# Memory cross-attention projections (mem0 and mem1) moved to the single-half PSUM path, with Q and V drained by the scalar engine

A Trainium2 kernel in raw Bass, reviewed for correctness before it was run.

## The reference

~~~python
import math
import jax, jax.numpy as jnp
from jax import lax
import numpy as np
D_MODEL = 1024
BATCH = 1
SEQ = 256
DEPTH = 1
MIX_WIDTH = D_MODEL
FNET_WIDTH = MIX_WIDTH // 2
FNET_GROUPS = 4
FNET_GROUP_DIM = FNET_WIDTH // FNET_GROUPS
HEAD_DIM = 64
N_Q_HEADS = (MIX_WIDTH - FNET_WIDTH) // HEAD_DIM
N_KV_HEADS = 2
GQA_GROUP = N_Q_HEADS // N_KV_HEADS
ATTN_WIDTH = N_Q_HEADS * HEAD_DIM
KV_WIDTH = N_KV_HEADS * HEAD_DIM
IN_WIDTH = FNET_WIDTH + ATTN_WIDTH + 2 * KV_WIDTH
D_FF = 2752
GRID_W = 64
AXIS_DIM = HEAD_DIM // 2
ROPE_THETA = 10000.0
Q_BLOCK = 128
EPS = 1e-6
def rms_norm(x, g):
    xf = x.astype(jnp.float32)
    y = xf * lax.rsqrt(jnp.mean(xf * xf, axis=-1, keepdims=True) + EPS)
    return (y * g.astype(jnp.float32)).astype(x.dtype)
def swiglu(h, w_gate, w_up, w_down):
    return (jax.nn.silu(h @ w_gate) * (h @ w_up)) @ w_down
def axial_rope_tables(seq):
    rows = seq // GRID_W
    row_idx = jnp.repeat(jnp.arange(rows, dtype=jnp.float32), GRID_W)
    col_idx = jnp.tile(jnp.arange(GRID_W, dtype=jnp.float32), rows)
    inv_freq = ROPE_THETA ** (-jnp.arange(0, AXIS_DIM, 2, dtype=jnp.float32) / AXIS_DIM)
    ang_r = row_idx[:, None] * inv_freq[None, :]
    ang_c = col_idx[:, None] * inv_freq[None, :]
    return jnp.cos(ang_r), jnp.sin(ang_r), jnp.cos(ang_c), jnp.sin(ang_c)
def rotate(x, cos, sin):
    half = x.shape[-1] // 2
    x1, x2 = x[..., :half], x[..., half:]
    c = cos[None, :, None, :].astype(x.dtype)
    s = sin[None, :, None, :].astype(x.dtype)
    return jnp.concatenate([x1 * c - x2 * s, x1 * s + x2 * c], axis=-1)
def apply_axial_rope(x, tables):
    cr, sr, cc, sc = tables
    return jnp.concatenate([rotate(x[..., :AXIS_DIM], cr, sr),
                            rotate(x[..., AXIS_DIM:], cc, sc)], axis=-1)
def fourier_mixer(hf, fnet_w, fnet_b):
    b, s, _ = hf.shape
    g = hf.reshape(b, s, FNET_GROUPS, FNET_GROUP_DIM).astype(jnp.float32)
    mixed = jnp.real(jnp.fft.fft2(g, axes=(1, 3), norm="ortho")).astype(hf.dtype)
    out = jnp.einsum('bsgc,gcd->bsgd', mixed, fnet_w) + fnet_b[None, None]
    return out.reshape(b, s, FNET_WIDTH)
def gqa_attention(q, k, v, q_norm, k_norm):
    b, s, _ = q.shape
    q = rms_norm(q.reshape(b, s, N_Q_HEADS, HEAD_DIM), q_norm)
    k = rms_norm(k.reshape(b, s, N_KV_HEADS, HEAD_DIM), k_norm)
    v = v.reshape(b, s, N_KV_HEADS, HEAD_DIM)
    tables = axial_rope_tables(s)
    q = apply_axial_rope(q, tables)
    k = apply_axial_rope(k, tables)
    scale = 1.0 / math.sqrt(HEAD_DIM)
    n_blocks = s // Q_BLOCK
    qb = q.reshape(b, n_blocks, Q_BLOCK, N_KV_HEADS, GQA_GROUP, HEAD_DIM)
    qb = jnp.moveaxis(qb, 1, 0)
    def attend_block(q_blk):
        scores = jnp.einsum('bqhgd,bkhd->bhgqk', q_blk, k).astype(jnp.float32) * scale
        p = jax.nn.softmax(scores, axis=-1).astype(v.dtype)
        return jnp.einsum('bhgqk,bkhd->bqhgd', p, v)
    o = lax.map(attend_block, qb)
    o = jnp.moveaxis(o, 0, 1)
    return o.reshape(b, s, ATTN_WIDTH)
def first_inputs(seed: int = 0) -> dict:
    key = jax.random.key(seed)
    ks = jax.random.split(key, 20)
    D, F = D_MODEL, D_FF
    nrm = lambda k, shape, fan_in: jax.random.normal(k, shape, jnp.float32) * fan_in ** -0.5
    gain = lambda k, n: 1.0 + 0.05 * jax.random.normal(k, (n,), jnp.float32)
    return {
        "x": jax.random.normal(ks[0], (BATCH, SEQ, D), jnp.float32),
        "ffn1_norm": gain(ks[1], D),
        "ffn1_w_gate": nrm(ks[2], (D, F), D),
        "ffn1_w_up": nrm(ks[3], (D, F), D),
        "ffn1_w_down": nrm(ks[4], (F, D), F),
        "mix_norm": gain(ks[5], D),
        "w_in": nrm(ks[6], (D, IN_WIDTH), D),
        "fnet_w": nrm(ks[7], (FNET_GROUPS, FNET_GROUP_DIM, FNET_GROUP_DIM), FNET_GROUP_DIM),
        "fnet_b": 0.02 * jax.random.normal(ks[8], (FNET_GROUPS, FNET_GROUP_DIM), jnp.float32),
        "q_norm": gain(ks[9], HEAD_DIM),
        "k_norm": gain(ks[10], HEAD_DIM),
        "w_out": nrm(ks[11], (MIX_WIDTH, D), MIX_WIDTH),
        "ffn2_norm": gain(ks[12], D),
        "ffn2_w_gate": nrm(ks[13], (D, F), D),
        "ffn2_w_up": nrm(ks[14], (D, F), D),
        "ffn2_w_down": nrm(ks[15], (F, D), F),
        "final_norm": gain(ks[16], D),
    }
def first_block(x, ffn1_norm, ffn1_w_gate, ffn1_w_up, ffn1_w_down, mix_norm, w_in,
              fnet_w, fnet_b, q_norm, k_norm, w_out, ffn2_norm, ffn2_w_gate,
              ffn2_w_up, ffn2_w_down, final_norm):
    for _ in range(DEPTH):
        x = x + 0.5 * swiglu(rms_norm(x, ffn1_norm), ffn1_w_gate, ffn1_w_up, ffn1_w_down)
        h = rms_norm(x, mix_norm)
        u = h @ w_in
        o0 = FNET_WIDTH
        o1 = o0 + ATTN_WIDTH
        o2 = o1 + KV_WIDTH
        f_out = fourier_mixer(u[..., :o0], fnet_w, fnet_b)
        a_out = gqa_attention(u[..., o0:o1], u[..., o1:o2], u[..., o2:], q_norm, k_norm)
        x = x + jnp.concatenate([f_out, a_out], axis=-1) @ w_out
        x = x + 0.5 * swiglu(rms_norm(x, ffn2_norm), ffn2_w_gate, ffn2_w_up, ffn2_w_down)
    return rms_norm(x, final_norm)
DEPTH_2 = 2
N_A = DEPTH_2 // 2
N_B = DEPTH_2 - N_A
CONV_W = 3
N_HEADS = 8
HEAD_DIM_2 = D_MODEL // N_HEADS
BLOCK = 256
TOPK = 3
Q_CHUNK = 32
ROT_DIM = HEAD_DIM_2 // 4
ROPE_THETA_2 = 500000.0
MEM_LEN = 256
MEM_HEADS = 4
MEM_HEAD_DIM = D_MODEL // MEM_HEADS
D_FF_2 = ((8 * D_MODEL + 3 * 256 - 1) // (3 * 256)) * 256
def rms_norm_2(x, g):
    x32 = x.astype(jnp.float32)
    y = x32 * lax.rsqrt(jnp.mean(x32 * x32, axis=-1, keepdims=True) + EPS)
    return (y * g.astype(jnp.float32)).astype(x.dtype)
def rope_cos_sin(positions):
    inv_freq = ROPE_THETA_2 ** (-jnp.arange(0, ROT_DIM, 2, dtype=jnp.float32) / ROT_DIM)
    ang = positions.astype(jnp.float32)[..., None] * inv_freq
    return jnp.cos(ang)[:, :, None, :], jnp.sin(ang)[:, :, None, :]
def apply_partial_rope(x, cos, sin):
    xr = x[..., :ROT_DIM].astype(jnp.float32)
    x1, x2 = xr[..., : ROT_DIM // 2], xr[..., ROT_DIM // 2:]
    rot = jnp.concatenate([x1 * cos - x2 * sin, x2 * cos + x1 * sin], axis=-1)
    return jnp.concatenate([rot.astype(x.dtype), x[..., ROT_DIM:]], axis=-1)
def short_conv_mixer(h, w_in, w_conv, w_out):
    b_gate, c_gate, u = jnp.split(h @ w_in, 3, axis=-1)
    z = c_gate * u
    conv = lax.conv_general_dilated(
        z, w_conv[:, None, :].astype(z.dtype), window_strides=(1,),
        padding=[(CONV_W - 1, 0)], dimension_numbers=("NWC", "WIO", "NWC"),
        feature_group_count=D_MODEL)
    return (b_gate * conv) @ w_out
def mem_cross_attention(h, mem_n, w_q, w_kv, w_o):
    bsz, seq, _ = h.shape
    q = (h @ w_q).reshape(bsz, seq, MEM_HEADS, MEM_HEAD_DIM)
    k, v = jnp.split(mem_n @ w_kv, 2, axis=-1)
    k = k.reshape(bsz, -1, MEM_HEADS, MEM_HEAD_DIM)
    v = v.reshape(bsz, -1, MEM_HEADS, MEM_HEAD_DIM)
    s = jnp.einsum("bshd,bmhd->bhsm", q, k).astype(jnp.float32) * (MEM_HEAD_DIM ** -0.5)
    p = jax.nn.softmax(s, axis=-1).astype(v.dtype)
    o = jnp.einsum("bhsm,bmhd->bshd", p, v).reshape(bsz, seq, D_MODEL)
    return o @ w_o
def swiglu_2(h, w_gu, w_down):
    g, u = jnp.split(h @ w_gu, 2, axis=-1)
    return (jax.nn.silu(g) * u) @ w_down
def shared_kv(x, kv_norm, w_kv, cos, sin):
    bsz, seq, _ = x.shape
    n_blocks = -(-seq // BLOCK)
    pad = n_blocks * BLOCK - seq
    k, v = jnp.split(rms_norm_2(x, kv_norm) @ w_kv, 2, axis=-1)
    k = apply_partial_rope(k.reshape(bsz, seq, N_HEADS, HEAD_DIM_2), cos, sin)
    v = v.reshape(bsz, seq, N_HEADS, HEAD_DIM_2)
    k = jnp.pad(k, ((0, 0), (0, pad), (0, 0), (0, 0)))
    v = jnp.pad(v, ((0, 0), (0, pad), (0, 0), (0, 0)))
    k_blk = k.transpose(0, 2, 1, 3).reshape(bsz, N_HEADS, n_blocks, BLOCK, HEAD_DIM_2)
    v_blk = v.transpose(0, 2, 1, 3).reshape(bsz, N_HEADS, n_blocks, BLOCK, HEAD_DIM_2)
    k_mean = jnp.mean(k_blk.astype(jnp.float32), axis=3)
    return k_blk, v_blk, k_mean
def moba_attention(h, w_q, w_o, cos, sin, k_blk, v_blk, k_mean):
    bsz, seq, _ = h.shape
    n_blocks = k_blk.shape[2]
    k_sel = min(TOPK, n_blocks)
    n_chunks = seq // Q_CHUNK
    scale = HEAD_DIM_2 ** -0.5
    q = apply_partial_rope((h @ w_q).reshape(bsz, seq, N_HEADS, HEAD_DIM_2), cos, sin)
    q_chunks = q.transpose(0, 2, 1, 3).reshape(bsz, N_HEADS, n_chunks, Q_CHUNK, HEAD_DIM_2)
    q_chunks = q_chunks.transpose(2, 0, 1, 3, 4)
    bi = jnp.arange(bsz)[:, None, None, None]
    hi = jnp.arange(N_HEADS)[None, :, None, None]
    def chunk_fn(args):
        c, q_c = args
        qpos = c * Q_CHUNK + jnp.arange(Q_CHUNK)
        qb = (c * Q_CHUNK) // BLOCK
        gate = jnp.einsum("bhqd,bhnd->bhqn", q_c.astype(jnp.float32), k_mean)
        past = jnp.arange(n_blocks) < qb
        gate = jnp.where(past[None, None, None, :], gate, -jnp.inf)
        _, idx = lax.top_k(gate, k_sel)
        valid = idx < qb
        kg = k_blk[bi, hi, idx]
        vg = v_blk[bi, hi, idx]
        s_sel = jnp.einsum("bhqd,bhqrkd->bhqrk", q_c, kg).astype(jnp.float32) * scale
        s_sel = jnp.where(valid[..., None], s_sel, -jnp.inf)
        s_sel = s_sel.reshape(bsz, N_HEADS, Q_CHUNK, k_sel * BLOCK)
        k_own = lax.dynamic_index_in_dim(k_blk, qb, axis=2, keepdims=False)
        v_own = lax.dynamic_index_in_dim(v_blk, qb, axis=2, keepdims=False)
        s_own = jnp.einsum("bhqd,bhkd->bhqk", q_c, k_own).astype(jnp.float32) * scale
        kpos = qb * BLOCK + jnp.arange(BLOCK)
        s_own = jnp.where((kpos[None, :] <= qpos[:, None])[None, None], s_own, -jnp.inf)
        p = jax.nn.softmax(jnp.concatenate([s_sel, s_own], axis=-1), axis=-1)
        p_sel = p[..., : k_sel * BLOCK].reshape(bsz, N_HEADS, Q_CHUNK, k_sel, BLOCK)
        p_own = p[..., k_sel * BLOCK:]
        o = jnp.einsum("bhqrk,bhqrkd->bhqd", p_sel.astype(vg.dtype), vg)
        o = o + jnp.einsum("bhqk,bhkd->bhqd", p_own.astype(v_own.dtype), v_own)
        return o
    out = lax.map(chunk_fn, (jnp.arange(n_chunks, dtype=jnp.int32), q_chunks))
    out = out.transpose(1, 0, 3, 2, 4).reshape(bsz, seq, D_MODEL)
    return out @ w_o
def second_inputs(seed: int = 0) -> dict:
    key = jax.random.key(seed)
    ks = jax.random.split(key, 24)
    f32 = jnp.float32
    def w(k, shape, fan_in):
        return jax.random.normal(k, shape, f32) * (fan_in ** -0.5)
    def gain(k, shape):
        return 1.0 + 0.02 * jax.random.normal(k, shape, f32)
    x = jax.random.normal(ks[0], (BATCH, SEQ, D_MODEL), f32)
    mem = jax.random.normal(ks[1], (BATCH, MEM_LEN, D_MODEL), f32)
    offset = jax.random.randint(ks[2], (BATCH, 1), 0, 8192, dtype=jnp.int32)
    positions = offset + jnp.arange(SEQ, dtype=jnp.int32)[None, :]
    return {
        "x": x,
        "mem": mem,
        "positions": positions,
        "norm_mix": gain(ks[3], (DEPTH_2, D_MODEL)),
        "norm_mem": gain(ks[4], (DEPTH_2, D_MODEL)),
        "norm_memkv": gain(ks[5], (DEPTH_2, D_MODEL)),
        "norm_ffn": gain(ks[6], (DEPTH_2, D_MODEL)),
        "norm_final": gain(ks[7], (D_MODEL,)),
        "conv_w_in": w(ks[8], (N_A, D_MODEL, 3 * D_MODEL), D_MODEL),
        "conv_w": w(ks[9], (N_A, CONV_W, D_MODEL), CONV_W),
        "conv_w_out": w(ks[10], (N_A, D_MODEL, D_MODEL), D_MODEL),
        "kv_norm": gain(ks[11], (D_MODEL,)),
        "w_kv": w(ks[12], (D_MODEL, 2 * D_MODEL), D_MODEL),
        "moba_w_q": w(ks[13], (N_B, D_MODEL, D_MODEL), D_MODEL),
        "moba_w_o": w(ks[14], (N_B, D_MODEL, D_MODEL), D_MODEL),
        "mem_w_q": w(ks[15], (DEPTH_2, D_MODEL, D_MODEL), D_MODEL),
        "mem_w_kv": w(ks[16], (DEPTH_2, D_MODEL, 2 * D_MODEL), D_MODEL),
        "mem_w_o": w(ks[17], (DEPTH_2, D_MODEL, D_MODEL), D_MODEL),
        "ffn_w_gu": w(ks[18], (DEPTH_2, D_MODEL, 2 * D_FF_2), D_MODEL),
        "ffn_w_down": w(ks[19], (DEPTH_2, D_FF_2, D_MODEL), D_FF_2),
    }
def second_block(x, mem, positions, norm_mix, norm_mem, norm_memkv, norm_ffn, norm_final,
              conv_w_in, conv_w, conv_w_out, kv_norm, w_kv, moba_w_q, moba_w_o,
              mem_w_q, mem_w_kv, mem_w_o, ffn_w_gu, ffn_w_down):
    cos, sin = rope_cos_sin(positions)
    k_blk = v_blk = k_mean = None
    for l in range(DEPTH_2):
        h = rms_norm_2(x, norm_mix[l])
        if l < N_A:
            x = x + short_conv_mixer(h, conv_w_in[l], conv_w[l], conv_w_out[l])
        else:
            j = l - N_A
            x = x + moba_attention(h, moba_w_q[j], moba_w_o[j], cos, sin, k_blk, v_blk, k_mean)
        x = x + mem_cross_attention(rms_norm_2(x, norm_mem[l]), rms_norm_2(mem, norm_memkv[l]),
                                    mem_w_q[l], mem_w_kv[l], mem_w_o[l])
        x = x + swiglu_2(rms_norm_2(x, norm_ffn[l]), ffn_w_gu[l], ffn_w_down[l])
        if l == N_A - 1:
            k_blk, v_blk, k_mean = shared_kv(x, kv_norm, w_kv, cos, sin)
    return rms_norm_2(x, norm_final)
def setup_inputs(seed=0):
    out = dict(first_inputs(seed))
    for name, value in second_inputs(seed + 1).items():
        if name != "x":
            out[name + "_2"] = value
    return out
def reference(
    x, ffn1_norm, ffn1_w_gate, ffn1_w_up, ffn1_w_down, mix_norm, w_in, fnet_w, fnet_b, q_norm,
    k_norm, w_out, ffn2_norm, ffn2_w_gate, ffn2_w_up, ffn2_w_down, final_norm, mem_2,
    positions_2, norm_mix_2, norm_mem_2, norm_memkv_2, norm_ffn_2, norm_final_2, conv_w_in_2,
    conv_w_2, conv_w_out_2, kv_norm_2, w_kv_2, moba_w_q_2, moba_w_o_2, mem_w_q_2, mem_w_kv_2,
    mem_w_o_2, ffn_w_gu_2, ffn_w_down_2,
):
    x = first_block(
        x, ffn1_norm, ffn1_w_gate, ffn1_w_up, ffn1_w_down, mix_norm, w_in, fnet_w, fnet_b,
        q_norm, k_norm, w_out, ffn2_norm, ffn2_w_gate, ffn2_w_up, ffn2_w_down, final_norm,
    )
    return second_block(
        x, mem_2, positions_2, norm_mix_2, norm_mem_2, norm_memkv_2, norm_ffn_2, norm_final_2,
        conv_w_in_2, conv_w_2, conv_w_out_2, kv_norm_2, w_kv_2, moba_w_q_2, moba_w_o_2,
        mem_w_q_2, mem_w_kv_2, mem_w_o_2, ffn_w_gu_2, ffn_w_down_2,
    )
_drawn_inputs = setup_inputs
def setup_inputs(seed=0):
    import zlib
    import numpy as np
    out = dict(_drawn_inputs(seed))
    spreads = {}
    factors = {'fnet_b': 2.73,
     'q_norm': 8.0,
     'k_norm': 8.0,
     'norm_mem_2': 8.0,
     'norm_memkv_2': 8.0,
     'norm_ffn_2': 3.566,
     'norm_final_2': 2.799,
     'kv_norm_2': 8.0}
    for name, (base, spread) in spreads.items():
        noise = np.random.default_rng([zlib.crc32(name.encode()), seed]).standard_normal(out[name].shape)
        drawn = base * np.exp(spread * noise) if base else spread * noise
        out[name] = __import__('jax').numpy.asarray(drawn.astype(out[name].dtype))
    for name, factor in factors.items():
        out[name] = (out[name] * factor).astype(out[name].dtype)
    return out
~~~

## The kernel before

This version passed the check below.

Parts that the change does not touch are left out, as marked.

~~~python
from contextlib import ExitStack
import numpy as np
import concourse.bass as bass
from concourse import mybir
F32 = mybir.dt.float32
F32R = mybir.dt.float32r
I32 = mybir.dt.int32
ALU = mybir.AluOpType
ACT = mybir.ActivationFunctionType
AX = mybir.AxisListType
P = 128
S = 256
D = 1024
KB = D // P
KP = KB // 2
NT = S // P
TILE = 16
RING = 3
FF = 22
WARM = 12
LAST = 2752 % P
EPS = 1e-6
GQ_DIM, MEM_DIM, MOBA_DIM = 64, 256, 128
GQ_HEADS = 10
MEM0 = [("v", 0), ("q", 0), ("q", 1), ("q", 2), ("q", 3), ("v", 1), ("v", 2), ("v", 3)]
MOBA = [("k", 0), ("k", 1), ("v", 0), ("q", 0), ("q", 1), ("k", 2), ("q", 2), ("v", 1), ("k", 3), ("q", 3), ("v", 2), ("v", 3),
        ("m", 0), ("m", 1)]
MEM1 = [("q", 0), ("q", 1), ("v", 0), ("k", 2), ("q", 2), ("k", 3), ("q", 3), ("v", 1), ("v", 2), ("v", 3)]
GQA = [("k", j) for j in range(KP)]
PARTS = {"gqa": GQA, "mem0": MEM0, "moba": MOBA, "mem1": MEM1}
STREAM = [
    ("gu0", FF), ("down0", FF // 2), ("w_in", 5), ("gqa", len(GQA)), ("w_out", KP),
    ("gu1", FF), ("down1", FF // 2), ("conv_in", 12), ("conv_out", KP),
    ("mem0", len(MEM0)), ("mem_o0", KP), ("gu2", FF), ("down2", FF // 2),
    ("moba", len(MOBA)), ("moba_o", KP), ("mem1", len(MEM1)), ("mem_o1", KP), ("gu3", FF), ("down3", FF // 2),
]
ADDS = ["down0", "w_out", "down1", "conv_out", "mem_o0", "down2", "moba_o", "mem_o1", "down3"]
ADD = {n: i for i, n in enumerate(ADDS)}
DOWNS = {n: i for i, n in enumerate(a for a in ADDS if a.startswith("down"))}
FIRST, COUNT = {}, {}
_t = 0
for _name, _n in STREAM:
    FIRST[_name], COUNT[_name] = _t, _n
    _t += _n
TILES = _t
DOWN_HALVES = [(d, i) for d in range(2) for i in range(FF // 2)]
A, B, C, DD = range(4)
PAIRS = [
    ("gu0", [A, B, C] * 7 + [A]), ("down0", [B, C, DD, A]),
    ("w_in", [B, C, A, B, A]), ("gqa", [A, B, A, B]), ("w_out", [A, B, A, B]),
    ("gu1", [A, C, B] * 7 + [A]), ("down1", [C, B, DD, A]),
    ("conv_in", [C, B, A] * 4), ("conv_out", [C, B, A, C]),
    ("mem0", [B, A, C, B] + [A, B] * 2), ("mem_o0", [A, B, A, B]),
    ("gu2", [A, C, B] * 7 + [A]), ("down2", [C, B, DD, A]),
    ("moba", [B, A, C, B, A] + [B, A] * 4 + [B]), ("moba_o", [A, B, A, B]),
    ("mem1", [A, C, B] + [A, B] * 3 + [A]), ("mem_o1", [B, A, B, A]),
    ("gu3", [B, C, A] * 7 + [B]), ("down3", [C, A, DD, B]),
]
NARROW = ("w_in", "moba")
PAIR, OUT, EMPTIED, REST, RESTS = {}, {}, {}, {}, []
_count, _emptied = {"drained": 0, "copied_out": 0}, {}
for _name, _pairs in PAIRS:
    for _j, _p in enumerate(_pairs):
        PAIR[_name, _j] = _p
        EMPTIED[_name, _j] = _emptied.get(_p)
        if _name in ADD:
            _emptied[_p] = ("added", KP * ADD[_name] + _j + 1)
            continue
        _by = "copied_out" if _name == "moba" and MOBA[_j][0] in "qv" else "drained"
        _count[_by] += 1
        OUT[_name, _j] = _emptied[_p] = (_by, _count[_by])
        if _name not in NARROW:
            REST[_name, _j] = len(RESTS)
            RESTS.append((_name, _j))
AHEAD = {"gqa": 1, "mem0": 4, "moba": 5, "mem1": 3}
O0, O1 = ("o", 0), ("o", 1)
PIECES = {
    "gqa": {0: ([(1, 0, 4)], [(1, 4, 6)]), 1: ([], [(1, 6, 8), (2, 0, 2)]), 2: ([], [(2, 2, 6)]), 3: ([], [(2, 6, 8), (3, 0, 3)]),
            4: ([], [(3, 3, 7)]), 5: ([], [(3, 7, 8), (O0, 0, 3)]), 6: ([], [(O0, 3, 6)]), 7: ([], [(O0, 6, 7), (O1, 0, 3)], [(O1, 3, 7)])},
    "mem0": {0: ([(4, 0, 4)], [(4, 4, 8), (5, 0, 4)]), 1: ([], [(5, 4, 8), (6, 0, 4)]), 2: ([], [(6, 4, 8), (7, 0, 5)]),
             3: ([(7, 5, 8)], [(O0, 0, 6)], [(O1, 0, 6)])},
    "moba": {0: ([(5, 0, 8)], [(6, 0, 8)]), 1: ([], [(7, 0, 8)]), 2: ([], [(8, 0, 8)]), 3: ([], [(9, 0, 8), (10, 0, 6)]),
             4: ([], [(10, 6, 8), (11, 0, 5)]), 5: ([], [(11, 5, 8), (12, 0, 5)]), 6: ([], [(12, 5, 8), (13, 0, 4)]),
             7: ([], [(13, 4, 8), (O0, 0, 3)], [(O0, 3, 7)])},
    "mem1": {0: ([(3, 0, 8), (4, 0, 8), (5, 0, 2)], [(5, 2, 8), (6, 0, 8)]), 1: ([], [(7, 0, 8), (8, 0, 3)]),
             2: ([], [(8, 3, 8), (9, 0, 4)]), 3: ([(9, 4, 8)], [(O0, 0, 6)], [(O1, 0, 6)])},
}
OUTPUT = {"gqa": "w_out", "mem0": "mem_o0", "moba": "moba_o", "mem1": "mem_o1"}
BEGUN = {OUTPUT[kind]: {j[1]: k1 for steps in units.values() for step in steps for j, _, k1 in step if j in (O0, O1)}
         for kind, units in PIECES.items()}
ROPES = [p for p in MOBA if p[0] in "qk"]
VECTORS = [("ffn1_norm", KB), ("mix_norm", KB), ("ffn2_norm", KB), ("final_norm", KB), ("norm_mix0", KB),
           ("norm_mix1", KB), ("norm_mem0", KB), ("norm_mem1", KB), ("norm_memkv0", KB), ("norm_memkv1", KB),
           ("norm_ffn0", KB), ("norm_ffn1", KB), ("norm_final", KB), ("kv_norm", KB), ("conv_w", 3 * KB),
           ("fnet_b", 4), ("q_norm", 1), ("k_norm", 1)]
CONSTS = [("head_ones", 2), ("ident", P), ("axial_cos", S), ("axial_sin", S), ("causal", P), ("inv_freq", 1)]
FOURIER = [("dft_feature", 2 * P), ("dft_cos", NT * S), ("dft_sin", NT * S)]
def columns(table):
    at, out = 0, {}
# ... lines 100 to 103 left out
VCOL, NV = columns(VECTORS)
CCOL, NC = columns(CONSTS)
FCOL, NF = columns(FOURIER)
SUMS = ["x0", "mem", "mix", "ffn2", "mix0", "mem0", "ffn0", "mix1", "mem1", "ffn1", "final"]
SUM = {n: i for i, n in enumerate(SUMS)}
FOLDED = [n for n in SUMS if n not in ("mix0", "final")]
FOLD = {n: i for i, n in enumerate(FOLDED)}
DIAGS = ["x0", "mem", "mix", "ffn2", "mix0", "mix0 first", "ffn0", "mix1", "ffn1", "final"]
DIAG = {n: i + 1 for i, n in enumerate(DIAGS)}
OPERANDS = ["x0", "memkv0", "mix", "ffn2", "mix0", "mem0", "ffn0", "memkv1", "kv", "mix1", "mem1", "ffn1"]
OPERAND = {n: i for i, n in enumerate(OPERANDS)}
GQ_UNITS = [(b, half) for b in range(4) for half in range(2)]
UNITS = {"gqa": 8, "mem0": 4, "moba": 8, "mem1": 4}
UNIT0 = {"gqa": 0, "mem0": 8, "moba": 12, "mem1": 20}
SCALE = {"gqa": GQ_DIM ** -0.5, "mem0": MEM_DIM ** -0.5, "moba": MOBA_DIM ** -0.5, "mem1": MEM_DIM ** -0.5}
TWO_PI = 2 * np.pi
# ... lines 120 to 122 left out
TURN = (_C1, _C2, _C3, float(TWO_PI - _C1 - _C2 - _C3))
ROUND = 1.5 * 2 ** 23
HALVES_SWAPPED = [(i + 16) % 32 for i in range(32)]
PI_BELOW = 3.1415925
ROOT_GUESS = float(0x5F3759DF)
ROOT_STEPS = 3
def program(nc, weights, x_t, mem_t, vectors, consts, fourier, fnet_w, positions, out_t):
    ctx = ExitStack()
    with ctx:
        def sb(name, shape, dt=F32):
            return ctx.enter_context(nc.sbuf_tensor(name, shape, dt))
        def sem(name):
            return ctx.enter_context(nc.semaphore(name))
# ... lines 136 to 177 left out
        bank = ctx.enter_context(nc.psum_tensor("bank", [P, 8, 2 * S], F32))
# ... lines 179 to 205 left out
        tile_done = sem("tile_done")
        rest_copied, drained, copied_out = sem("rest_copied"), sem("drained"), sem("copied_out")
        acc_done = sem("acc_done")
        gated, whole, h_rounded, h_split = sem("gated"), sem("whole"), sem("h_rounded"), sem("h_split")
        added, six_added = sem("added"), sem("six_added")
        rounded, split_done = sem("rounded"), sem("split_done")
        squared, folded, summed = sem("squared"), sem("folded"), sem("summed")
        factor, spread, spread_taken = sem("factor"), sem("spread"), sem("spread_taken")
        linked = sem("linked")
        trig_ready, trig_done = sem("trig_ready"), sem("trig_done")
# ... lines 216 to 227 left out
        out_gained, out_ready, stored = sem("out_gained"), sem("out_ready"), sem("stored")
        EMPTIES = {"added": added, "drained": drained, "copied_out": copied_out}
        def out_of(engine, name, j):
            by, count = OUT[name, j]
            engine.wait_ge(EMPTIES[by], count)
        CONST_DMAS = 2 * 16
        FOURIER_DMAS = 4 * 16
        def landings(t):
            n = 0
            for u in range(t % RING, t + 1, RING):
                halves = any(FIRST[d] <= u < FIRST[d] + COUNT[d] for d in DOWNS)
                n += 0 if u < RING else 2 if halves else 1
            return 16 * n
        def plan(kind):
            units = []
            for n in range(UNITS[kind]):
                if kind == "gqa":
                    b, half = GQ_UNITS[n]
                    rows = slice(half * GQ_DIM, (half + 1) * GQ_DIM)
                    units.append(dict(q=[q_t[rows, b, :]], k=[gk_t[rows, :]], v=[v_s[:, :, 0:P]],
                                      rows=rows, blocks=(4 + b, 5 + b), causal=False))
                elif kind == "moba":
                    units.append(dict(q=[q_t[:, n, :]], k=[k_t[:, n, :]], v=[v_s[:, :, n * P:(n + 1) * P]],
                                      rows=slice(0, P), blocks=(n, n + 1), causal=True, v_tile=MOBA.index(("v", n // 2))))
                else:
                    parts = PARTS[kind]
                    units.append(dict(q=[q_t[:, 2 * n + i, :] for i in range(2)],
                                      k=[k_t[:, 2 * n + i, :] for i in range(2)],
                                      v=[v_s[:, :, (2 * n + i) * P:(2 * n + i + 1) * P] for i in range(2)],
                                      rows=slice(0, P), blocks=(2 * n, 2 * n + 2), causal=False,
                                      qk_tile=max(parts.index(p) for p in (("q", n), ("k", n)) if p in parts),
                                      v_tile=parts.index(("v", n))))
            return units
        def ended(kind, n, i):
            return [piece[0] for piece in PIECES[kind][n][i] if piece[-1] == KB]
        block = ctx.enter_context(nc.Block())
        @block.sync
        def _(sp):
            for b in range(KP):
                sp.dma_start(rows_of(raw[0][:], 2 * b, 2 * b + 2), rows_of(weights[0], 2 * b, 2 * b + 2)).then_inc(start_landed[b], 16)
            for i in range(2 * (RING - 1)):
                t, a, b = 1 + i // 2, i % 2 * KB // 2, (i % 2 + 1) * KB // 2
                sp.dma_start(rows_of(raw[t][:], a, b), rows_of(weights[t], a, b)).then_inc(start_landed[KP + i], 16)
            sp.dma_start(con[:], consts).then_inc(const_landed, 16)
            sp.dma_start(pos, positions).then_inc(const_landed, 16)
            def tiles(t0, t1):
                for t in range(t0, t1):
                    sp.wait_ge(weight_lo, t - RING + 1)
                    sp.dma_start(raw[t % RING][:], weights[t]).then_inc(landed[t % RING], 16)
            def down_tiles(n):
                t0 = FIRST[f"down{n}"]
                for i in range(FF // 2):
                    slot = (t0 + i) % RING
                    sp.wait_ge(weight_lo, t0 + i - RING + 1)
                    for half, (d, u) in enumerate(DOWN_HALVES[2 * i:2 * i + 2]):
                        sp.dma_start(raw[slot][:, 8 * half:8 * half + 8, :].rearrange("p (k m) c -> p k m c", k=2),
                                     weights[t0 + u].rearrange("p (k m) c -> p k m c", k=2)[:, :, 4 * d:4 * d + 4, :]
                                     ).then_inc(landed[slot], 16)
            tiles(RING, 2 * RING)
            sp.dma_start(mem, mem_t).then_inc(mem_landed, 16)
            tiles(2 * RING, 4 * RING)
            for name, dst in (("dft_feature", v_s[:, 0, 256:512]), ("dft_cos", v_s[:, 0, 512:1024]),
                              ("dft_sin", v_s[:, 1, 512:1024])):
                a, b = FCOL[name]
                sp.dma_start(dst, fourier[:, a:b]).then_inc(fourier_landed, 16)
            sp.dma_start(f_w, fnet_w).then_inc(fourier_landed, 16)
            tiles(4 * RING, FIRST["down0"])
            down_tiles(0)
            tiles(FIRST["w_in"], FIRST["down1"])
            down_tiles(1)
            tiles(FIRST["conv_in"], FIRST["gu2"] + 4)
            sp.wait_ge(a_scores, UNIT0["mem0"] + UNITS["mem0"])
            sp.dma_start(mem, mem_t).then_inc(mem_landed, 16)
            tiles(FIRST["gu2"] + 4, FIRST["down2"])
            down_tiles(2)
# ... lines 303 to 331 left out
        def _(pe):
# ... lines 333 to 414 left out
            def spread_diagonal(count, half, at=stat):
                pe.wait_ge(factor, count)
                for t in range(NT):
                    mm = pe.matmul(at[:, half, t * P:(t + 1) * P], ones[:], diag[:, t, :], start=True, stop=True)
# ... lines 419 to 441 left out
            def down(n_ffn, norm_name, beside={}):
                name = f"down{n_ffn}"
                t0 = FIRST[name]
                def run(i, half0, d, ks, ms):
                    w = wt[(t0 + i) % RING]
                    blocks = [(8 * half0 + 4 * n + m, k, m, bank[:, 2 * PAIR[name, 2 * d + m // 2] + m % 2, :],
                               slice(0, LAST if k == FF - 1 and n_ffn < 2 else P))
                              for n, k in enumerate(ks) for m in ms]
                    for at, k, m, out, r in blocks:
                        with_hi(out, w[r, 0, at, :], h[r, k], k == 0)
                    if ks[0] % 4 == 2 * d and ms[0] == 0:
                        pe.wait_ge(weight_lo, t0 + i + 1)
                    for at, k, m, out, r in blocks:
                        mm = with_rest(out, w[r, 1, at, :], h[r, k], k == FF - 1)
                        if k == FF - 1 and (d, m) in ((0, 1), (0, 3), (1, 1), (1, 2)):
                            mm.then_inc(acc_done, 1)
                    return mm
# ... lines 459 to 482 left out
                    mm.then_inc(tile_done, 1)
            def residual(name, ready, b0=0, b1=KP, ks=None):
                for b in range(b0, b1):
                    k0, k1 = ks or (BEGUN.get(name, {}).get(b, 0), KB)
                    square_tile(FIRST[name] + b, banks_for(name, b, k0 == 0), h, ready=ready if b < 2 else None, ks=(k0, k1),
                                cuts=(6,) if b == 0 and k0 < 6 < k1 else ())
            def part(kind, j, ks=(0, KB), **more):
                what = PARTS[kind][j][0]
                t, out = FIRST[kind] + j, banks_for(kind, j, ks[0] == 0)
                if kind == "moba":
                    src = h[:, KB:2 * KB] if what == "q" else mn if what == "m" else xn
                else:
                    src = xn if what == "q" else mn
                if what == "v":
                    value_tile(t, out, src, ks=ks, beside=more.get("beside", {}), narrow=kind in NARROW)
                else:
                    square_tile(t, out, src, ks=ks, narrow=kind in NARROW, **more)
            def attention(kind, ready):
                u0, units = UNIT0[kind], plan(kind)
                def pieces(n, i):
                    for j, k0, k1 in PIECES[kind][n][i]:
                        if j in (O0, O1):
                            residual(OUTPUT[kind], ready, j[1], j[1] + 1, (k0, k1))
                        else:
                            part(kind, j, ks=(k0, k1))
                def scores(*ns):
                    for n in ns:
                        u, a = u0 + n, units[n]
                        if u >= 2:
                            pe.wait_ge(a_exp, u - 1)
                        if "qk_tile" in a:
                            out_of(pe, kind, a["qk_tile"])
                        if kind == "moba":
                            pe.wait_ge(head_turned, ROPES.index(("q", n // 2)) + 1)
                        if kind == "gqa":
                            pe.wait_ge(qk_done, 2 if n < 4 else 3)
                    for t in range(NT):
                        keys = (t + 1) * P if units[ns[0]]["causal"] else S
                        for i in range(len(units[ns[0]]["q"])):
                            for n in ns:
                                a = units[n]
                                mm = pe.matmul(acc[(u0 + n) % 2][:, t, 0:keys], a["q"][i][:, t * P:(t + 1) * P],
                                               a["k"][i][:, 0:keys], start=i == 0, stop=i == len(a["q"]) - 1)
                    mm.then_inc(a_scores, len(ns))
                for j in range(AHEAD[kind]):
                    if PAIR[kind, j] == C:
                        out_of(pe, kind, j)
                paired = kind == "gqa"
                if paired:
                    scores(0, 1)
                else:
                    scores(0)
                    scores(1)
                for n, a in enumerate(units):
                    u = u0 + n
                    pieces(n, 0)
                    pe.wait_ge(a_probs, u + 1)
                    if u:
                        pe.wait_ge(a_turned_copied, u)
                    for t in range(NT):
                        for kt in range(t + 1 if a["causal"] else NT):
                            mm = pe.transpose(acc[2][:, kt, t * P:(t + 1) * P], probs[u % 2][:, t, kt * P:(kt + 1) * P],
                                              c("ident"))
                    mm.then_inc(a_turned, 1)
                    if n + 2 < len(units) and not paired:
                        scores(n + 2)
                    elif n + 2 < len(units) and n % 2 == 0:
                        scores(n + 2, n + 3)
                    pieces(n, 1)
                    if "v_tile" in a:
                        out_of(pe, kind, a["v_tile"])
                    pe.wait_ge(a_turned_copied, u + 1)
                    if u:
# ... lines 556 to 569 left out
            gate_up(0, "x0")
            down(0, "mem", {1: lambda: sums("mem"), 4: lambda: spread_factor("mem")})
            pe.wait_ge(const_landed, CONST_DMAS)
            qk_sq = [work[:, 4, :], work[:, 5, :], work[:, 6, :], scratch[:, 6, :], scratch[:, 7, :]]
# ... lines 574 to 628 left out
            for j in range(COUNT["conv_in"]):
                square_tile(FIRST["conv_in"] + j, banks_for("conv_in", j), xn, ready=operand("mix0") if j == 0 else None,
                            beside={1: {5: lambda: spread_factor("mix0")}, 2: {5: lambda: spread_diagonal(DIAG["mix0 first"], 0)}}.get(j, {}))
                if j == 0:
                    sums("mix0")
            residual("conv_out", lambda k: [(y_split, k // 2 + 1)])
            def memory_attention(layer):
                kind = f"mem{layer}"
                first = PARTS[kind].index(("q", 0))
                for j in range(AHEAD[kind]):
                    part(kind, j, **(dict(ready=operand(kind)) if j == first else {}), beside=norm(kind).get(j - first, {}))
                attention(kind, lambda k: [(a_split, UNIT0[kind] + k // 2 + 1)])
            memory_attention(0)
            gate_up(2, "ffn0")
            down(2, "ffn0")
            for j in range(AHEAD["moba"]):
                part("moba", j, **({0: dict(ready=operand("kv")), 3: dict(ready=operand("mix1"))}.get(j, {})),
                     beside=norm("mix1").get(j, {}))
            attention("moba", lambda k: [(a_split, UNIT0["moba"] + k + 1)])
            memory_attention(1)
# ... lines 649 to 651 left out
            spread_factor("final")
        @block.scalar
        def _(act):
            act.dma_start(vec[:], vectors).then_inc(vec_landed, 16)
            for b in range(KP):
                act.dma_start(x[:, pair(b), :], x_t[:, pair(b), :]).then_inc(x_landed[b], 16)
            act.wait_ge(ones_set, 2)
            act.activation(small[:, 0, 0, :], ones[:, 0:NT], ACT.Copy)
            def split(t):
                if t >= TILES:
                    return
                act.wait_ge(landed[t % RING], landings(t))
                act.wait_ge(tile_done, t - RING + 1)
                act.activation(wt[t % RING][:, 0], raw[t % RING][:], ACT.Copy).then_inc(weight_hi, 1)
            def after(t):
                split(t + RING)
            def rest(name, j, col=None, factors=0):
                i, src = REST[name, j], pair_banks(name, j)[:, :, S:2 * S]
                act.wait_ge(tile_done, FIRST[name] + j + 1)
                if i >= 3:
                    out_of(act, *RESTS[i - 3])
                if col is None:
                    act.activation(rest_s[i % 3][:], src, ACT.Copy).then_inc(rest_copied, 1)
                else:
                    act.wait_ge(factor, factors)
                    for n in range(NT):
                        e = act.activation(rest_s[i % 3][:, n, :], src[:, n, :], ACT.Copy, scale=col[:, n:n + 1])
                    e.then_inc(rest_copied, 1)
            def rest_part(kind, j):
                what, i = PARTS[kind][j]
                if kind == "moba":
                    src = pair_banks(kind, j)
                    if what == "q":
                        act.wait_ge(tile_done, FIRST[kind] + j + 1)
                        act.activation(q_t[:, pair(i), :], src[:, :, 0:S], ACT.Copy).then_inc(copied_out, 1)
                    elif what == "v":
                        act.wait_ge(tile_done, FIRST[kind] + j + 1)
                        act.wait_ge(factor, DIAG["mix1"])
                        for n in range(NT):
                            e = act.activation(v_s[:, n, 2 * P * i:2 * P * (i + 1)], src[:, n, 0:S], ACT.Copy, scale=col_x[:, n:n + 1])
                        e.then_inc(copied_out, 1)
                elif what != "v":
                    rest(kind, j)
                else:
                    rest(kind, j, col_m, DIAG["mem"])
            def round_pair(b, src, gain, dst):
                for k in range(2 * b, 2 * b + 2):
                    e = act.activation(dst[:, k, 0, :], src[:, k, :], ACT.Copy, scale=v(gain, k))
                e.then_inc(rounded, 1)
            def square_pair(b, src):
                act.activation(work[:, pair(b), :], src[:, pair(b), :], ACT.Square).then_inc(squared, 1)
            def stream_pair(b, write, gain, name):
                act.wait_ge(added, KP * ADD[write] + b + 1)
                if gain:
                    round_pair(b, x, gain, xn)
                if b == 0:
                    act.wait_ge(summed, SUM[name])
                square_pair(b, x)
            def stream(write, gain, name):
                for b in range(KP):
                    stream_pair(b, write, gain, name)
                    if b < KP - 1:
                        after(FIRST[write] + b)
            def gate_up(n):
                phase = f"gu{n}"
                t0 = FIRST[phase]
                for j in range(FF):
                    rows = LAST if n < 2 and j == FF - 1 else P
                    if j == 0:
                        rest(phase, 0)
# ... lines 722 to 727 left out
                    gate = gu_s[j % 3][0:rows, 0, :]
                    out_of(act, phase, j)
                    act.activation(gate, gate, ACT.Silu).then_inc(gated, 1)
                    act.wait_ge(whole, FF * n + j + 1)
                    act.activation(h[0:rows, j, 0, :], gate, ACT.Copy).then_inc(h_rounded, 1)
                    if n == 0 and j == 3:
                        act.wait_ge(mem_landed, 16)
                        act.wait_ge(summed, SUM["mem"])
                        for b in range(KP):
                            square_pair(b, mem)
            def down(n, gain, name, at_3=None):
                write = f"down{n}"
                t0 = FIRST[write]
                for i in range(FF // 2 - 2):
                    after(t0 + i)
                    if i == 2 and at_3:
                        at_3()
                    if i in (6, 7):
# ... lines 746 to 755 left out
            def attention(kind):
# ... lines 757 to 779 left out
                for n, a in enumerate(units):
# ... lines 781 to 786 left out
                    if a["causal"]:
                        act.activation(probs_t[u % 2][:, 0, :], acc[2][:, 0, :], ACT.Copy)
                        act.activation(probs_t[u % 2][:, 1, P:S], acc[2][:, 1, P:S], ACT.Copy).then_inc(a_turned_copied, 1)
                    else:
                        act.activation(probs_t[u % 2], acc[2], ACT.Copy).then_inc(a_turned_copied, 1)
                    if n:
                        later(n - 1)
# ... lines 794 to 798 left out
                    b0, b1 = a["blocks"]
                    act.activation(h[a["rows"], b0:b1, 0, :], acc[3][a["rows"], 0:b1 - b0, :], ACT.Copy).then_inc(a_rounded, 1)
                later(len(units) - 1)
            def start(i, tile, k0, k1, whole_tile):
                act.wait_ge(start_landed[i], 16)
                act.activation(rows_of(wt[tile][:, 0], k0, k1), rows_of(raw[tile][:], k0, k1),
                               ACT.Copy).then_inc(weight_hi if whole_tile else start_hi, 1)
            act.wait_ge(vec_landed, 16)
            for b in range(KP):
# ... lines 808 to 822 left out
            for j in range(3):
# ... lines 824 to 826 left out
                dst = (work[:, 4, :], work[:, 5:7, :], scratch[:, 6:8, :])[j]
                act.activation(dst, src, ACT.Square).then_inc(qk_squared, 1)
            def features_copied(g):
                act.wait_ge(f_feat, g + 1)
                if g >= 2:
                    act.wait_ge(f_seq, g - 1)
                act.activation(probs[g % 2], feat, ACT.Copy).then_inc(f_feat_copied, 1)
            after(FIRST["w_in"] + 3)
            features_copied(0)
            act.wait_ge(v_turned, 1)
            act.activation(v_s[:, :, 0:P], acc[3][:, 0, :].rearrange("p (t d) -> p t d", t=NT), ACT.Copy).then_inc(v_copied, 1)
            for g in range(4):
                act.wait_ge(f_seq, g + 1)
                if g >= 2:
                    act.wait_ge(f_out, g - 1)
                act.activation(probs_t[g % 2][:, 0, :], seq[:, 0, :], ACT.Copy).then_inc(f_seq_copied, 1)
                if g < 3:
                    features_copied(g + 1)
# ... lines 845 to 858 left out
            for p in range(KP):
                for m in range(2):
# ... lines 861 to 864 left out
                    if p and m == 0:
                        act.wait_ge(y_split, p)
                    act.activation(tap_s[:, m, :], z_s[:, m, 2:S + 2], ACT.Copy, scale=v("conv_w", 2 * KB + k)).then_inc(tap_begun, 1)
                rest("conv_in", 3 * p + 2)
                after(FIRST["conv_in"] + 3 * p + 2)
                act.wait_ge(y_whole, p + 1)
                act.activation(h[:, pair(p), 0, :], tap_s, ACT.Copy).then_inc(y_rounded, 1)
            stream("conv_out", "norm_mem0", "mem0")
            after(FIRST["mem0"] - 1)
# ... lines 874 to 908 left out
        def _(dve):
# ... lines 910 to 920 left out
            def after(t):
                split(t + RING - 1)
            def rest_pair(name, b, src, gain, dst):
                dve.wait_ge(rounded, KP * OPERAND[name] + b + 1)
                for k in range(2 * b, 2 * b + 2):
                    e = dve.scalar_tensor_tensor(dst[:, k, 1, :], src[:, k, :], v(gain, k), dst[:, k, 0, :].bitcast(F32),
                                                 ALU.mult, ALU.subtract)
                e.then_inc(split_done, 1)
            def add(out, home, scale):
                link(dve.scalar_tensor_tensor(home, out[:, :, S:2 * S], scale, home, ALU.mult, ALU.add))
                return dve.scalar_tensor_tensor(home, out[:, :, 0:S], scale, home, ALU.mult, ALU.add)
            def add_pair(write, b, scale):
                if write in DOWNS:
                    dve.wait_ge(acc_done, KP * DOWNS[write] + b + 1)
                else:
                    dve.wait_ge(tile_done, FIRST[write] + b + 1)
                add(pair_banks(write, b), x[:, pair(b), :], scale).then_inc(added, 1)
            def add_final_banks(write, scale, told=None):
                out = pair_banks(write, KP - 1)
                dve.wait_ge(acc_done, KP * DOWNS[write] + KP)
# ... lines 941 to 943 left out
                dve.wait_ge(tile_done, FIRST[write] + FF // 2)
                add(out[:, 1:2], x[:, KB - 1:KB, :], scale).then_inc(added, 1)
            def stream(write, gain, name):
                for b in range(KP + 1):
# ... lines 948 to 955 left out
            def inverse_root(n, done=None):
# ... lines 957 to 959 left out
                for step in range(ROOT_STEPS):
# ... lines 961 to 965 left out
                    else:
                        link(e)
            def on_diagonal(col):
                for t in range(NT):
                    e = dve.tensor_scalar(diag[:, t, :], c("ident"), col[:, t:t + 1], None, ALU.mult)
                e.then_inc(factor, 1)
            def factors(name, col, at=stat):
                dve.wait_ge(summed, SUM[name] + 1)
                link(dve.tensor_scalar(root[:, 0, 0:NT], at[:, 0, 0:NT], 1.0 / D, EPS, ALU.mult, ALU.add))
# ... lines 975 to 980 left out
                else:
                    dve.tensor_copy(col[:], root[:, 1, 0:NT]).then_inc(spread_taken, 1)
                    dve.wait_ge(spread_taken, SUM[name] + 1)
            def spread_to(name, r):
                dve.wait_ge(spread, DIAG[name])
                dve.tensor_copy(r[:], stat[:, 1, :]).then_inc(spread_taken, 1)
                dve.wait_ge(spread_taken, SUM[name] + 1)
# ... lines 988 to 995 left out
            def scaled(name, j, dst, r):
                if name in NARROW:
                    dve.wait_ge(tile_done, FIRST[name] + j + 1)
                    dve.tensor_tensor(dst, pair_banks(name, j)[:, :, 0:S], both(r), ALU.mult).then_inc(drained, 1)
                    return
                whole_of(name, j, dst)
                dve.tensor_tensor(dst, dst, both(r), ALU.mult).then_inc(drained, 1)
            def gate_up(n, name):
                phase = f"gu{n}"
                t0 = FIRST[phase]
                def scaled_halves(j):
# ... lines 1007 to 1010 left out
                    for m in range(2):
                        r = slice(m * LAST, (m + 1) * LAST)
                        e = dve.tensor_tensor(gu_s[j % 3][0:LAST, m, :], sum_s[r, :], r_x[r, :], ALU.mult)
                    e.then_inc(drained, 1)
                def multiplied(j, rows=P):
                    gate, up = (gu_s[j % 3][0:rows, i, :] for i in range(2))
# ... lines 1017 to 1038 left out
                rest(FF - 1, LAST if n < 2 else P)
            def down(n, gain, name, scale, between={}):
                write = f"down{n}"
                t0 = FIRST[write]
# ... lines 1043 to 1056 left out
            def part(kind, j):
# ... lines 1058 to 1061 left out
                if what == "v":
                    col, src, at = col_m if of_memory else col_x, pair_banks(kind, j), REST[kind, j]
                    dve.wait_ge(rest_copied, at + 1)
                    for n in range(NT):
                        e = dve.scalar_tensor_tensor(v_s[:, n, 2 * P * i:2 * P * (i + 1)], src[:, n, 0:S], col[:, n:n + 1],
                                                     rest_s[at % 3][:, n, :], ALU.mult, ALU.add)
                    e.then_inc(drained, 1)
                elif what == "q":
                    whole_of(kind, j, q_t[:, pair(i), :], drained)
# ... lines 1071 to 1076 left out
            def turn(what, j):
                head, partner = (q_t if what == "q" else k_t)[0:32, pair(j), :], work[0:32, 4:6, :]
                out_of(dve, "moba", MOBA.index((what, j)))
                if ROPES.index((what, j)):
                    dve.wait_ge(head_turned, ROPES.index((what, j)))
                link(dve.stream_shuffle(partner, head, HALVES_SWAPPED))
                dve.tensor_tensor(head, head, both(m_cos[:], 2, 32), ALU.mult)
# ... lines 1084 to 1195 left out
            def heads_in(j):
# ... lines 1197 to 1199 left out
                src = pair_banks("w_in", 0)
                dve.wait_ge(tile_done, FIRST["w_in"] + 1)
                dve.tensor_tensor(gk_t, src[:, 0, 0:S], r_x[:], ALU.mult)
                dve.tensor_tensor(gv_t, src[:, 1, 0:S], r_x[:], ALU.mult).then_inc(drained, 1)
            heads_in(0)
            after(FIRST["w_in"] + 1)
# ... lines 1206 to 1251 left out
            after(FIRST["conv_in"])
            dve.wait_ge(spread, DIAG["mix0"])
            link(dve.tensor_copy(r_x[:], stat[:, 1, :]))
            on_diagonal(col_1)
            link(dve.tensor_tensor(r_2[:], r_x[:], r_x[:], ALU.mult))
            dve.wait_ge(pads_set, 1)
            for p in range(KP):
# ... lines 1259 to 1272 left out
                if p == 0:
                    dve.wait_ge(spread, DIAG["mix0 first"])
                    dve.tensor_copy(r_1[:], stat[:, 0, :]).then_inc(spread_taken, 1)
                j = 3 * p + 2
# ... lines 1277 to 1338 left out
            factors("final", col_x, acc[0])
            dve.wait_ge(spread, DIAG["final"])
            dve.wait_ge(out_gained, 1)
            for b in range(KP):
# ... lines 1343 to 1380 left out
def kernel(**inputs):
# ... lines 1382 to 1432 left out
    args = [nc.dram_tensor(n, t.shape, mybir.dt.from_np(t.dtype), kind="ExternalInput").ap() for n, t in arrays.items()]
    args.append(nc.dram_tensor("out_t", (P, KB, S), F32, kind="ExternalOutput").ap())
# ... lines 1435 to 1439 left out
~~~

## The change

The Q and V projections of both memory cross-attentions, and the K tiles k2 and k3 of mem1, now use the narrow tile form that `w_in` and `moba` already use, in which the whole result sits in columns `0:S` of its bank. The scalar engine copies Q into `q_t` and scaled V into `v_s` directly and signals `copied_out`. This removes the copies into `rest_s` and the vector engine's adds. K stays with the vector engine, so the score matmuls now wait for each Q and K tile on that tile's own semaphore.

~~~diff
--- before.py
+++ after.py
@@ -55,9 +55,9 @@
     ("moba", [B, A, C, B, A] + [B, A] * 4 + [B]), ("moba_o", [A, B, A, B]),
     ("mem1", [A, C, B] + [A, B] * 3 + [A]), ("mem_o1", [B, A, B, A]),
     ("gu3", [B, C, A] * 7 + [B]), ("down3", [C, A, DD, B]),
 ]
-NARROW = ("w_in", "moba")
+NARROW = ("w_in", "moba", "mem0", "mem1")
 PAIR, OUT, EMPTIED, REST, RESTS = {}, {}, {}, {}, []
 _count, _emptied = {"drained": 0, "copied_out": 0}, {}
 for _name, _pairs in PAIRS:
     for _j, _p in enumerate(_pairs):
@@ -65,9 +65,9 @@
         EMPTIED[_name, _j] = _emptied.get(_p)
         if _name in ADD:
             _emptied[_p] = ("added", KP * ADD[_name] + _j + 1)
             continue
-        _by = "copied_out" if _name == "moba" and MOBA[_j][0] in "qv" else "drained"
+        _by = "copied_out" if _name in ("moba", "mem0", "mem1") and PARTS[_name][_j][0] in "qv" else "drained"
         _count[_by] += 1
         OUT[_name, _j] = _emptied[_p] = (_by, _count[_by])
         if _name not in NARROW:
             REST[_name, _j] = len(RESTS)
@@ -254,9 +254,9 @@
                     units.append(dict(q=[q_t[:, 2 * n + i, :] for i in range(2)],
                                       k=[k_t[:, 2 * n + i, :] for i in range(2)],
                                       v=[v_s[:, :, (2 * n + i) * P:(2 * n + i + 1) * P] for i in range(2)],
                                       rows=slice(0, P), blocks=(2 * n, 2 * n + 2), causal=False,
-                                      qk_tile=max(parts.index(p) for p in (("q", n), ("k", n)) if p in parts),
+                                      qk_tiles=[parts.index(p) for p in (("q", n), ("k", n)) if p in parts],
                                       v_tile=parts.index(("v", n))))
             return units
         def ended(kind, n, i):
             return [piece[0] for piece in PIECES[kind][n][i] if piece[-1] == KB]
@@ -509,10 +509,10 @@
                     for n in ns:
                         u, a = u0 + n, units[n]
                         if u >= 2:
                             pe.wait_ge(a_exp, u - 1)
-                        if "qk_tile" in a:
-                            out_of(pe, kind, a["qk_tile"])
+                        for j in a.get("qk_tiles", ()):
+                            out_of(pe, kind, j)
                         if kind == "moba":
                             pe.wait_ge(head_turned, ROPES.index(("q", n // 2)) + 1)
                         if kind == "gqa":
                             pe.wait_ge(qk_done, 2 if n < 4 else 3)
@@ -678,18 +678,19 @@
                         e = act.activation(rest_s[i % 3][:, n, :], src[:, n, :], ACT.Copy, scale=col[:, n:n + 1])
                     e.then_inc(rest_copied, 1)
             def rest_part(kind, j):
                 what, i = PARTS[kind][j]
-                if kind == "moba":
+                if kind in NARROW:
                     src = pair_banks(kind, j)
+                    col, factors = (col_x, DIAG["mix1"]) if kind == "moba" else (col_m, DIAG["mem"])
                     if what == "q":
                         act.wait_ge(tile_done, FIRST[kind] + j + 1)
                         act.activation(q_t[:, pair(i), :], src[:, :, 0:S], ACT.Copy).then_inc(copied_out, 1)
                     elif what == "v":
                         act.wait_ge(tile_done, FIRST[kind] + j + 1)
-                        act.wait_ge(factor, DIAG["mix1"])
+                        act.wait_ge(factor, factors)
                         for n in range(NT):
-                            e = act.activation(v_s[:, n, 2 * P * i:2 * P * (i + 1)], src[:, n, 0:S], ACT.Copy, scale=col_x[:, n:n + 1])
+                            e = act.activation(v_s[:, n, 2 * P * i:2 * P * (i + 1)], src[:, n, 0:S], ACT.Copy, scale=col[:, n:n + 1])
                         e.then_inc(copied_out, 1)
                 elif what != "v":
                     rest(kind, j)
                 else:
~~~

## The check

The check is the build for the chip, then a run in the instruction-level simulator with its race detector on. The run must end, and the outputs must be finite and agree with the reference within bounds. The ways it can end:

A. it passes
B. a data race: two accesses to the same memory (SBUF, PSUM or DRAM) that nothing orders, a PSUM bank conflict among them
C. a semaphore race: a wait that different increments can meet, or an increment or clear that is not ordered with a wait and can change what the wait sees
D. deadlock or hang: instructions wait on each other for ever, whether the build finds the cycle, the simulator stops, or the run times out
E. NaN or inf turns up in an output or on the way
F. wrong values: finite, but they differ from the reference by more than the check allows
G. a read of memory that was never written or still holds another tile's data, or an access out of bounds
H. the build refuses the kernel: no space, an operand or instruction that the hardware rules do not allow, or a check of the builder such as low-precision accumulation
I. the chip stops the program with an error

## The review, before the run

**Split of one semaphore into two (highest risk).** Before, every mem tile incremented `drained`, so a wait on one tile also covered every earlier vector-engine drain. Now Q and V use `copied_out`.
- MEM1 has no `("k", 0)` or `("k", 1)`. Those heads come from `("m", 0)` and `("m", 1)` of MOBA, which are `drained`.
- For mem1 units 0 and 1, `qk_tiles` holds only the Q tile, so the score wait no longer covers `k_t`.
- Another wait does cover it. `moba` tiles 12 and 13 use pairs A and B, and `moba_o` 0 and 1 reuse A and B. `EMPTIED` for those two is therefore `drained` at tiles 12 and 13, and PE reaches `moba_o` before mem1.
- mem0 takes its K from the `gqa` tiles. `gqa` 2 and 3 sit in A and B, and `w_out` 0 and 1 wait for them. Closed.
- Units 2 and 3 of mem1 wait for both q2/k2 and q3/k3, each on its own semaphore.

**Counts.** `copied_out` runs 1–8 for mem0 (four Q, four V), 9–16 for moba and 17–24 for mem1. Only the scalar engine increments it, in tile order. `drained` loses mem0 entirely and keeps k2 and k3 of mem1. `turn`, `out_of` and `EMPTIED` all read the tables, so they shift together.

**PSUM pairs.**
- mem0 tile 2 (C) is guarded by `if PAIR[kind, j] == C: out_of(pe, kind, j)`, now `copied_out` 3.
- mem1 tile 1 (C) waits for 18 in the same way.
- `mem_o0` 0 and 1 wait for `copied_out` 7 and 8.
- Each narrow bank has one reader, after `tile_done`, so no two engines meet in a bank.

**`rest_s` ring.** RESTS is now gu0 22, gqa 4, gu1 22, conv_in 12, gu2 22, gu3 22. gu2 tile 0 has index 60, uses slot 0 and waits for RESTS[57], which is conv_in 9 in the same slot. gu3 tile 0 has index 82 and waits for gu2 tile 19. Both are sound.

**`q_t` and `v_s` reuse.** The new scalar-engine writes follow `act.wait_ge(tile_done, ...)`. PE runs in order, so that wait covers the earlier attention's reads. The rope writes in `q_t` reach PE through `head_turned` for moba and through `qk_done` for gqa. The Fourier constants in `v_s` were read by PE long before. The second `mem` load waits for `a_scores` 12, which follows every mem0 Q copy.

**Deadlock.** The scalar copies sit where the `rest` copies were. The old `drained` signal already needed those copies plus a vector step, so the Q and V dependencies shrink. mem1 K no longer needs a scalar step if it goes through `scaled`, whose narrow branch waits only for `tile_done`.

**Scaling.** Q was written unscaled and still is. V used `col_m` in both terms; now `scale=col[:, n:n+1]` with `col_m` and `factor` at `DIAG["mem"]`. `col_m` was already read this late by mem1.

**Numerics.** The factor 8 gains on `norm_mem_2` and `norm_memkv_2` give logits of spread near 64, so precision matters. GQA has the same spread from `q_norm` and `k_norm`, and its Q and K already come from narrow `w_in`. That makes a loss of the correction terms unlikely.

**Operand rules.** The Trainium skill's PSUM page lets the scalar engine read PSUM; the moba path already does this into the same buffers.

**Least trust.** The vector engine's `part` is unchanged, and its first four lines are not shown. Its `what == "v"` branch indexes `REST[kind, j]`, which no longer exists for the mem kinds. moba Q and V were already absent from REST, so a guard must exist. If that guard names moba alone rather than NARROW or `OUT`, the Python build stops with a KeyError. The edits elsewhere replace the literal `"moba"` with care, which suggests the guard is general.

A 74%, B 7%, C 2%, D 3%, E 1%, F 4%, G 1%, H 7%, I 1%.

Forecast: A

## The result

The version passed the check. It also gave the right result on a Trainium2 chip.

## An earlier try

An earlier version of this change failed with a data race:

~~~text
RaceCondition: Single-core race (core 0)
READ(k_t) without proper synchronization with prior op WRITE(k_t) which is DVE instruction #1043, but this READ is only synchronized with DVE instructions through #1042.
Prior Instruction I-12958 : DVE TensorTensor wait:S[tile_done]>=164 out=[dt.float32@k_t_set+1536:[[2048, 128], [1, 512]]] in=[dt.float32@bank_set:[[4096, 128], [512, 2], [1, 256]], dt.float32@r_m_set:[[256, 128], [0, 2], [1, 256]]] op=AluOpType.mult  update:S[drained]++1
Current Instruction I-7552 :  PE Matmult wait:S[copied_out]>=21 out=[dt.float32@bank_set+2560:[[4096, 128], [1, 256]]] in=[dt.float32@k_t_set+1536:[[2048, 128], [1, 256]], dt.float32@q_t_set+1536:[[2048, 128], [1, 128]]] start_tensor_calc=True stop_tensor_calc=False tile_size=(128, 128) tile_position=(0, 0) 
~~~

From that version to this one:

~~~diff
--- before.py
+++ after.py
@@ -249,19 +249,19 @@
                 elif kind == "moba":
                     units.append(dict(q=[q_t[:, n, :]], k=[k_t[:, n, :]], v=[v_s[:, :, n * P:(n + 1) * P]],
                                       rows=slice(0, P), blocks=(n, n + 1), causal=True, v_tile=MOBA.index(("v", n // 2))))
                 else:
                     parts = PARTS[kind]
                     units.append(dict(q=[q_t[:, 2 * n + i, :] for i in range(2)],
                                       k=[k_t[:, 2 * n + i, :] for i in range(2)],
                                       v=[v_s[:, :, (2 * n + i) * P:(2 * n + i + 1) * P] for i in range(2)],
                                       rows=slice(0, P), blocks=(2 * n, 2 * n + 2), causal=False,
-                                      qk_tile=max(parts.index(p) for p in (("q", n), ("k", n)) if p in parts),
+                                      qk_tiles=[parts.index(p) for p in (("q", n), ("k", n)) if p in parts],
                                       v_tile=parts.index(("v", n))))
             return units
         def ended(kind, n, i):
             return [piece[0] for piece in PIECES[kind][n][i] if piece[-1] == KB]
         block = ctx.enter_context(nc.Block())
         @block.sync
         def _(sp):
             for b in range(KP):
                 sp.dma_start(rows_of(raw[0][:], 2 * b, 2 * b + 2), rows_of(weights[0], 2 * b, 2 * b + 2)).then_inc(start_landed[b], 16)
@@ -504,20 +504,20 @@
                         if j in (O0, O1):
                             residual(OUTPUT[kind], ready, j[1], j[1] + 1, (k0, k1))
                         else:
                             part(kind, j, ks=(k0, k1))
                 def scores(*ns):
                     for n in ns:
                         u, a = u0 + n, units[n]
                         if u >= 2:
                             pe.wait_ge(a_exp, u - 1)
-                        if "qk_tile" in a:
-                            out_of(pe, kind, a["qk_tile"])
+                        for j in a.get("qk_tiles", ()):
+                            out_of(pe, kind, j)
                         if kind == "moba":
                             pe.wait_ge(head_turned, ROPES.index(("q", n // 2)) + 1)
                         if kind == "gqa":
                             pe.wait_ge(qk_done, 2 if n < 4 else 3)
                     for t in range(NT):
                         keys = (t + 1) * P if units[ns[0]]["causal"] else S
                         for i in range(len(units[ns[0]]["q"])):
                             for n in ns:
                                 a = units[n]
~~~

## Which parts matter

Each of these was run through the same check:

- the change without its part at lines 59 to 59 (from `NARROW = ("w_in", "moba")`) of the kernel before: deadlocked ("DeadlockException: Deadlock detected! / simulate(): machine quiescent with 18 timeline(s) still parked — deadlock: /   core 0 I-11915: parked on SemWait { wait: SyncWait { sync_type: semaphore, id: 162, ant_name: Some("a_scores"), wait_mode: sem_ge_imm, wait_value: Some(9), wait_reg: None }, receive_overhead_ns: 7 }")
- the change without its part at lines 689 to 691 (from `act.wait_ge(factor, DIAG["mix1"])`) of the kernel before: deadlocked ("DeadlockException: Deadlock detected! / simulate(): machine quiescent with 11 timeline(s) still parked — deadlock: /   core 0 I-10000: parked on DeviceAcquire { device: Engine { engine: Activation, component: WAIT_STAGE }, role: OTHER, parts: DeviceParts { mask: 65535, mode: 0 } }")

## Why

The change moves eight mem0 tiles and eight of the ten mem1 tiles from `drained` to `copied_out`. It holds because every reader now waits, directly or through an earlier wait in its own program, on the semaphore its own producer raises.

**K of mem1, the riskiest place.** `copied_out` reaches 8 after mem0 and 16 after moba. In mem1, q0 is 17, q1 18, v0 19, q2 20, q3 21. The tiles k2 and k3 stay on `drained`, raised by the vector engine. mem1 starts at tile 158, so k3 (j=5) is finished at `tile_done` 164.

The earlier try kept `qk_tile=max(...)`. For unit 3 that picks q3 (index 6) over k3 (index 5), so PE waited only for `copied_out` 21. The tool printed exactly those numbers: PE `wait:S[copied_out]>=21` against a vector write with `wait:S[tile_done]>=164` at `k_t_set+1536`, the start of K block 6. Under one semaphore the maximum was enough, because one engine raised it in order. With two producers it is not. The line `for j in a.get("qk_tiles", ()):` waits for both.

Unit 2 had the same hole on paper, yet the first report names unit 3. Tiles 3 (k2) and 5 (k3) share pair A, and `pieces(0, 0)` starts tile 5 before `scores(2)`. The `EMPTIED` entry for tile 5 therefore covers k2, if `banks_for`, left out above, waits on it. Tile 7, which would cover k3, starts only after `scores(3)`.

**K made elsewhere.** Units 0 and 1 of mem1 use moba tiles 12 and 13, and mem0 uses the gqa tiles. The `EMPTIED` entries of `moba_o` 0 and 1 name moba 12 and 13 on `drained`, and those of `w_out` 0 and 1 name gqa 2 and 3, which come after gqa 0 and 1 on the same semaphore. The clean run agrees.

**Path and table must agree.** With `NARROW` left at `("w_in", "moba")`, the tables still expect `copied_out` for mem0, but `rest_part` takes the `rest` branch, which never raises it. In PE's code, `out_of(pe, kind, j)` for the C tile (mem0 tile 2, count 3) comes before `scores(0)`. The scalar increments in moba wait for moba's `tile_done`, which PE reaches only after mem0. So PE waits for `copied_out`, and the parked instruction waits for `a_scores` 9, the first mem0 unit after eight gqa units.

**The factor of V.** `act.wait_ge(factor, factors)` asks for `DIAG["mem"]`, which is 2. `DIAG["mix1"]` is 8, a factor that belongs after `down2`. mem0's first tile is v0. With the old wait the scalar engine stops before its first `copied_out`, and PE then stops at the wait for the C tile at the latest (at mem0 tile 3, which reuses pair B of v0, if `banks_for` waits on `EMPTIED`), ahead of the work that leads to factor 8. The part-out run deadlocked. Its message names a blocked Activation wait stage and no semaphore, so the chain comes from the code. `col_x` in place of `col_m`, with a wait that could be met, would scale V by the wrong factor; not run.

**Reuse.** The scalar writes to `q_t` and `v_s` follow `tile_done`, and PE's earlier reads precede those tiles in its program. The `rest_s` ring keeps its three slots while `RESTS` gets shorter: gu2 tile 0 is index 60 and waits for 57, conv_in 9.

**Not settled.** The guard in the vector engine's `part` is left out; the clean build implies that it keeps the mem Q and V tiles away from `REST[kind, j]`. How narrow tiles treat the correction terms is not shown, nor by what margin the values pass. The `_by` line was not run alone.

## On a chip

The version also gave the right result on a Trainium2 chip, so the pass did carry over. The PSUM page of the Trainium skill says that two engines in the same bank and quadrant at once raise an error on the chip, so the `tile_done` wait and the `copied_out` or `drained` wait around each narrow bank matter there too. The numerical margin on the chip is not shown.

## The review in hindsight

The forecast was right. The deciding step was to treat "Split of one semaphore into two" as the main risk and follow each K tile to its own signal. "Units 2 and 3 of mem1 wait for both q2/k2 and q3/k3, each on its own semaphore" is the very point on which the earlier try raced. Its counts for `copied_out` and the `rest_s` ring hold, and the tool message confirms its guess that mem1 K takes the narrow branch of `scaled`.

The place of least trust, the guard in the vector engine's `part`, rested on lines left out, and the doubt was fair. The weak step is numerics: "That makes a loss of the correction terms unlikely" argues from `w_in` alone, without working out what a narrow tile keeps. The outcome agrees, but the argument did not establish it. The factor index was checked, though the review did not say that the old `DIAG["mix1"]` would have hung mem0.

## What to carry to other kernels

When some producers move from one semaphore to another, look for every wait on the latest of several tiles: it covers the others while one engine raises one semaphore in order, but need not once two engines raise two. Replace it with one wait per producer, and ask for each case whether buffer reuse happens to cover it, since here only one unit was reported. When a table decides which semaphore a reader waits on, check that the branch which raises it is chosen by the same condition. When a branch written for one layer is reused by an earlier one, check that its wait counts can already be met there.
